# A change to a kernel

A Trainium2 kernel in raw Bass. Each change is traced through the code before it is run; then its result is given, and at the end why.

## The inputs

From the reference program:

~~~python
D_MODEL = 1024
BATCH = 1
SEQ = 1024
DEPTH = 1
DEC_BATCH = 1
DEC_SEQ = 1024
PAST_LEN = 128
D_MIX = D_MODEL
HEAD_DIM = 64
N_Q_HEADS = 8
N_KV_HEADS = 2
D_ATT = N_Q_HEADS * HEAD_DIM
D_KV = N_KV_HEADS * HEAD_DIM
D_LRU = D_MIX - D_ATT
N_LRU_BLOCKS = 8
LRU_BLOCK = D_LRU // N_LRU_BLOCKS
CONV_W = 4
CONV_PAD_LEFT = 2
LRU_C = 8.0
D_IN = D_ATT + 2 * D_KV + 2 * D_LRU
SPLITS = (D_ATT, D_ATT + D_KV, D_ATT + 2 * D_KV, D_ATT + 2 * D_KV + D_LRU)
GRID_W = 64
ROPE_THETA = 10000.0
ROPE_FREQS = HEAD_DIM // 4
Q_BLOCK = 128
N_EXPERTS = 64
TOP_K = 6
N_GROUPS = 8
TOPK_GROUPS = 4
D_EXPERT = 256
D_SHARED = 256
ROUTED_SCALE = 2.5
MOE_BLOCK = 128
N_MOD = 6
EPS = 1e-6
DN_ALPHA = (2.0 * DEPTH) ** 0.25
DN_BETA = (8.0 * DEPTH) ** -0.25
kernel_name = 'hybrid_rglru_gqa_moe_encoder'
~~~

The reference program's inputs, by name, type and shape:

~~~text
x_prompt: float32 [1, 1024, 1024]
x_sample: float32 [1, 1024, 1024]
c_prompt: float32 [1, 1024]
c_sample: float32 [1, 1024]
w_ada: float32 [1, 1024, 6144]
b_ada: float32 [1, 6144]
w_in: float32 [1, 1024, 1792]
q_norm_g: float32 [1, 64]
k_norm_g: float32 [1, 64]
conv_w: float32 [1, 4, 512]
conv_b: float32 [1, 512]
lru_wa: float32 [1, 2, 8, 64, 64]
lru_ba: float32 [1, 2, 512]
lru_wx: float32 [1, 2, 8, 64, 64]
lru_bx: float32 [1, 2, 512]
lru_lambda: float32 [1, 2, 512]
attn_out_g: float32 [1, 512]
lru_out_g: float32 [1, 512]
w_out: float32 [1, 1024, 1024]
ln1_g: float32 [1, 1024]
ln1_b: float32 [1, 1024]
w_router: float32 [1, 1024, 64]
router_bias: float32 [1, 64]
w_exp_in: float32 [1, 64, 1024, 512]
w_exp_out: float32 [1, 64, 256, 1024]
w_sh_in: float32 [1, 1024, 512]
w_sh_out: float32 [1, 256, 1024]
ln2_g: float32 [1, 1024]
ln2_b: float32 [1, 1024]
~~~

## The kernel

This version passes the check below. Parts that the changes do not touch are left out, as marked.

~~~python
from contextlib import ExitStack
import numpy as np
import concourse.bass as bass
from concourse import mybir
F32 = mybir.dt.float32
I32 = mybir.dt.int32
U32 = mybir.dt.uint32
ALU = mybir.AluOpType
ACT = mybir.ActivationFunctionType
AX = mybir.AxisListType
P = 128
D = 1024
KD = D // P
NB = 2
SEQ = 1024
T = NB * SEQ
NT = T // P
HD = 64
NQ = 8
NKV = 2
# ... lines 21 to 24 left out
KL = D_LRU // P
D_QKV = D_ATT + 2 * D_KV
D_IN = D_QKV + 2 * D_LRU
N_MOD = 6
EPS = 1e-6
ALPHA = 2.0 ** 0.25
CONV_W = 4
LRU_C = 8.0
N_EXP = 64
TOP_K = 6
N_GRP = 8
TOP_GRP = 4
D_E = 256
ROUTED_SCALE = 2.5
GRID_W = 64
RING = 4
CUMS = RING + 1 + N_EXP
ROPE_FREQS = HD // 4
def passed(eng, sem):
    eng.sem_inc(sem, 1)
class Chain:
    def __init__(self, eng, sem, trip=0, per=0, base=0):
        self.eng, self.sem, self.trip, self.per, self.base, self.n = eng, sem, trip, per, base, 0
    def __call__(self, ins):
        ins.then_inc(self.sem, 1)
        self.n += 1
        self.eng.wait_ge(self.sem, self.trip * self.per + self.base + self.n)
    def closed(self):
        assert self.n == self.per, (self.n, self.per)
def conditioning(nc, w_ada, b_ada, cT, mod_d, list_d, acc_d, u2_d):
    HALF = N_MOD * D // 2
    BANKS = HALF // 512
    used = []
    with ExitStack() as ctx:
        sb = lambda n, s, d=F32: ctx.enter_context(nc.sbuf_tensor(n, s, d))
        sem = lambda n: used.append(nc.alloc_semaphore(n)) or used[-1]
# ... lines 61 to 63 left out
        bias = sb("ada_bias", [NB, 2, HALF])
        mod = sb("ada_mod", [NB, 2, HALF])
        acc = ctx.enter_context(nc.psum_tensor("ada_acc", [P, BANKS, 512], F32))
        small_in, w_in_ring, silu_done, slot_free, half_done, acc_free, mod_done, stored = (
            sem("ada_small_in"), [sem(f"ada_w_in{r}") for r in range(RING)], sem("ada_silu"), sem("ada_slot_free"), sem("ada_half_done"),
            sem("ada_acc_free"), sem("ada_mod_done"), sem("ada_stored"))
# ... lines 70 to 72 left out
        block = ctx.enter_context(nc.Block())
        @block.gpsimd
        def _(pool):
            nc.gpsimd.memset(fill[:, :, 1:2], 0).then_inc(fills, 1)
            nc.gpsimd.iota(fill[:, :, 0:1], [[0, 4], [1, P], [0, 1]], base=T, channel_multiplier=0).then_inc(fills, 1)
            nc.gpsimd.memset(zero[:], 0.0).then_inc(fills, 1)
        @block.sync
        def _(sp):
            sp.dma_start(c[:], cT).then_inc(small_in, 16)
            for b in range(NB):
                sp.dma_start(bias[b:b + 1, :, :], b_ada.rearrange("a (h n) -> a h n", h=2)).then_inc(small_in, 16)
            with sp.Fori(0, 2) as half:
                for k in range(KD):
                    sp.wait_ge(slot_free, half * KD + (k + 1))
                    sp.dma_start(w[:, k % RING, :], w_ada[k * P:(k + 1) * P, bass.ds(half * HALF, HALF)]).then_inc(w_in_ring[k % RING], 16)
            sp.wait_ge(mod_done, 2)
            sp.dma_start(mod_d, mod[:].rearrange("b h n -> b (h n)")).then_inc(stored, 16)
            sp.wait_ge(stored, 16)
        @block.scalar
        def _(act):
            act.wait_ge(small_in, 16 * (1 + NB))
            nc.scalar.activation(sc[:], c[:], ACT.Silu).then_inc(silu_done, 1)
            act.wait_ge(fills, 3)
            lists = list_d[0:N_EXP * T, :].rearrange("(h p r) c -> h p (r c)", p=P, r=512)
            for h in range(N_EXP * T // (P * 512)):
                act.dma_start(lists[h], fill[:].rearrange("p r c -> p (r c)")).then_inc(lists_out, 16)
            act.dma_start(acc_d[T:, :], zero[:]).then_inc(lists_out, 16)
            act.dma_start(u2_d[T:, :], zero[:]).then_inc(lists_out, 16)
            act.wait_ge(lists_out, 16 * (N_EXP * T // (P * 512) + 2))
        @block.tensor
        def _(pe):
            pe.sem_inc(slot_free, RING)
            pe.wait_ge(silu_done, 1)
            with pe.Fori(0, 2) as half:
                pe.wait_ge(acc_free, half + 1)
                for k in range(KD):
                    pe.wait_ge(w_in_ring[k % RING], half * (16 * KD // RING) + 16 * (k // RING + 1))
                    for n in range(BANKS):
                        mm = nc.tensor.matmul(acc[0:NB, n, :], sc[:, k, :], w[:, k % RING, n * 512:(n + 1) * 512],
                                              start=(k == 0), stop=(k == KD - 1))
                    mm.then_inc(slot_free, 1)
        @block.vector
        def _(dve):
            dve.sem_inc(acc_free, 1)
            dve.wait_ge(small_in, 16 * (1 + NB))
            for half in range(2):
                dve.wait_ge(slot_free, RING + KD * (half + 1))
                nc.vector.tensor_tensor(mod[:, half, :].rearrange("b (n f) -> b n f", f=512), acc[0:NB, :, :],
                                        bias[:, half, :].rearrange("b (n f) -> b n f", f=512), ALU.add).then_inc(mod_done, 1)
                dve.wait_ge(mod_done, half + 1)
                dve.sem_inc(acc_free, 1)
    nc.clear_and_free_semaphores(used)
    nc.all_engine_barrier()
def input_projection(nc, x, w_in, mod_cols, rope, qk_gain, ident_d, xl_d, gl_d, keep, apart):
    GT = 4
    qT, kT, v = keep
    with ExitStack() as ctx:
        sb = lambda n, s, d=F32: ctx.enter_context(nc.sbuf_tensor(n, s, d))
        ps = lambda n, s: ctx.enter_context(nc.psum_tensor(n, s, F32))
        sem = lambda n: ctx.enter_context(nc.semaphore(n))
# ... lines 133 to 138 left out
        st = sb("ip_stats", [P, GT, 2, 6])
        mv = sb("ip_mv", [P, GT, 2])
        ve = sb("ip_ve", [P, GT])
        sd = sb("ip_sd", [P, GT])
        rstd = sb("ip_rstd", [P, GT])
# ... lines 144 to 158 left out
        const_in, w_loaded, modc_in, modc_free, x_in, x_free = (sem("ip_const_in"), sem("ip_w_loaded"), sem("ip_modc_in"),
                                                                sem("ip_modc_free"), [sem("ip_x_in0"), sem("ip_x_in1")], sem("ip_x_free"))
        scale_ready = sem("ip_scale_ready")
        var_ready, sd_ready, xn_ready = sem("ip_var_ready"), sem("ip_sd_ready"), sem("ip_xn_ready")
# ... lines 163 to 167 left out
        steps = sem("ip_dve_steps")
        block = ctx.enter_context(nc.Block())
        FEAT = 2 * KL
        @block.sync
        def _(sp):
            sp.dma_start(ident[:], ident_d).then_inc(const_in, 16)
            sp.dma_start(tab[:], rope).then_inc(const_in, 16)
            sp.dma_start(gain[:], qk_gain.partition_broadcast(P)).then_inc(const_in, 16)
            with sp.Fori(0, NB) as b:
                for h in range(2):
                    for f in range(FEAT):
                        sp.wait_ge(feat_staged, (b * 2 + h) * FEAT + (f + 3))
                        passed(sp, apart)
                        dst = (xl_d if f < KL else gl_d)[(f % KL) * P:(f % KL + 1) * P, bass.ds(b * SEQ + h * 512, 512)]
                        sp.dma_start(dst, stage[:, f % 2, :]).then_inc(stage_stored[f % 2], 16)
            for r in range(2):
                sp.wait_ge(stage_stored[r], 16 * (1 + NB * 2 * FEAT // 2))
        @block.gpsimd
        def _(pool):
            def rows(b, h):
                pool.dma_start(xg[:, h, :, :], x[bass.ds(b * SEQ + h * 512, 512), :].rearrange("(j p) d -> p j d", p=P)).then_inc(x_in[h], 16)
            rows(0, 0)
            for k in range(KD):
                pool.dma_start(w[:, k, :], w_in[k * P:(k + 1) * P, :]).then_inc(w_loaded, 16)
            with pool.Fori(0, NB) as b:
                pool.wait_ge(modc_free, b + 1)
                passed(pool, apart)
                pool.dma_start(modc[:], mod_cols[b], allow_slow_non_contiguous=True).then_inc(modc_in, 16)
                pool.wait_ge(x_free, b * 2 + 2)
                passed(pool, apart)
                rows(b, 1)
                pool.wait_ge(x_free, b * 2 + 3)
                passed(pool, apart)
                rows((b + 1) % NB, 0)
            pool.wait_ge(x_in[0], 16 * (NB + 1))
# ... lines 203 to 263 left out
        def _(act):
# ... lines 265 to 274 left out
            with act.Fori(0, NB) as b:
                act.wait_ge(scale_ready, b + 1)
                for h in range(2):
# ... lines 278 to 298 left out
                    def rot_out(j):
                        act.wait_ge(rot_mm, (b * 2 + h) * GT + (j + 1) + 2)
                        tok = bass.ds(b * SEQ + (h * GT + j) * P, P)
                        nc.scalar.activation(qT[:, :, tok], pR[:, 0, :].rearrange("p (i t) -> p i t", t=P), ACT.Copy)
                        at = bass.ds(b * 512 + j * P, P)
                        rows = slice(h * HD, (h + 1) * HD)
# ... lines 305 to 316 left out
        def _(pe):
# ... lines 318 to 361 left out
def rg_lru(nc, xl_d, gl_d, gate_w, chan, lruT, apart):
    TAPS, CB, BA, BX, LAM = 0, 4, 5, 7, 9
    with ExitStack() as ctx:
        sb = lambda n, s, d=F32: ctx.enter_context(nc.sbuf_tensor(n, s, d))
        sem = lambda n: ctx.enter_context(nc.semaphore(n))
# ... lines 367 to 384 left out
        gain2_ready, gain_ready, gelu_ready, done = sem("lru_gain2_ready"), sem("lru_gain_ready"), sem("lru_gelu_ready"), sem("lru_done")
        steps = sem("lru_dve_steps")
        block = ctx.enter_context(nc.Block())
# ... lines 388 to 399 left out
        def _(sp):
            def prep(c):
                sp.wait_ge(prep_free, c + 1)
                sp.dma_start(ch[:], chan[c]).then_inc(prep_in, 16)
                sp.dma_start(wg[:], gate_w[c]).then_inc(prep_in, 16)
                sp.dma_start(xl[:, :, 2:2 + SEQ], xl_d[bass.ds(c * P, P), :].rearrange("p (b t) -> p b t", b=NB)).then_inc(prep_in, 16)
            def gate_branch(c):
                sp.wait_ge(scan_free, c + 1)
                sp.dma_start(gl[:], gl_d[bass.ds(c * P, P), :].rearrange("p (b t) -> p b t", b=NB)).then_inc(gl_in, 16)
            prep(0)
            with sp.Fori(0, KL - 1) as c:
                prep(c + 1)
                gate_branch(c)
            gate_branch(KL - 1)
        @block.vector
        def _(dve):
# ... lines 416 to 489 left out
        def _(pe):
            pe.sem_inc(gate_read, 4)
            with pe.Fori(0, KL) as c:
                pe.wait_ge(prep_in, c * 48 + 48)
                for b in range(NB):
                    pe.wait_ge(xc_ready, c * NB + (b + 1))
                    pe.wait_ge(gate_read, (c * NB + (b + 1)) * 4)
                    for d in range(2):
                        for g in range(2):
                            for t in range(2):
                                m = nc.tensor.matmul(pg[:, d, g, t * 512:(t + 1) * 512], wg[:, 2 * d + g, :], conv_of(c, b, slice(t * 512, (t + 1) * 512)),
                                                     start=True, stop=True)
                            m.then_inc(gate_mm, 1)
        @block.scalar
        def _(act):
# ... lines 505 to 548 left out
def attention(nc, mod_d, w_out, chan_gain, consts, keep, lruT, shared, apart):
    qT, kT, v = keep
    wo, cg, cst, grow, mrow, rms = shared
    GQ = NQ // NKV
    KT = SEQ // P
# ... lines 554 to 556 left out
    with ExitStack() as ctx:
        sb = lambda n, s, d=F32: ctx.enter_context(nc.sbuf_tensor(n, s, d))
        ps = lambda n, s: ctx.enter_context(nc.psum_tensor(n, s, F32))
        sem = lambda n: used.append(nc.alloc_semaphore("at_" + n)) or used[-1]
        half = sb("at_half", [P, 2 * NT])
# ... lines 562 to 575 left out
        pX = ps("at_pX", [P, 2, 512])
# ... lines 577 to 579 left out
        const_in, wo_in, gain_in, wo_folded, mods_in, once = (sem("const_in"), sem("wo_in"), sem("gain_in"), sem("wo_folded"), sem("mods_in"),
                                                             sem("once"))
# ... lines 582 to 587 left out
        var_ready, rms_ready, steps = sem("var_ready"), sem("rms_ready"), sem("dve_steps")
        block = ctx.enter_context(nc.Block())
# ... lines 590 to 600 left out
        def _(sp):
# ... lines 602 to 618 left out
        def _(pool):
            nc.gpsimd.memset(half[:], -0.5).then_inc(once, 1)
            pool.wait_ge(once, 1)
            pool.wait_ge(var_ready, 1)
            nc.gpsimd.tensor_tensor(rms[:], var[:], half[:], ALU.pow).then_inc(rms_ready, 1)
            pool.wait_ge(rms_ready, 1)
        @block.scalar
        def _(act):
            def exps(n):
# ... lines 628 to 630 left out
                nc.scalar.activation(pr[:, n % 2, :], pS[:, n % 2, :], ACT.Exp, bias=nm[:, n % 16:n % 16 + 1],
                                     accum_out=rs[:, n % 16:n % 16 + 1]).then_inc(exp_ready, 1)
# ... lines 633 to 663 left out
        def _(dve):
# ... lines 665 to 682 left out
            def normalised(m):
                dve.wait_ge(av_mm, m + 1)
                dve.wait_ge(rr_copied, m + 1)
                heads, tok = tile_cols(m)
# ... lines 687 to 729 left out
        def _(pe):
            ident, ones = cst[:, 0, :], cst[:, 2, :]
            def scores(n):
# ... lines 733 to 738 left out
                for h in range(2):
                    rows = slice(h * HD, (h + 1) * HD)
# ... lines 741 to 751 left out
            def values(m, part):
# ... lines 753 to 757 left out
                heads, _ = tile_cols(m)
# ... lines 759 to 780 left out
            for n in range(END):
# ... lines 782 to 793 left out
                t = is_tile(n, 16)
                if t is not None:
# ... lines 796 to 802 stand in the diff
    GQ = NQ // NKV
    NX = 3
    FC = D_E // P
    KT = NT // NB
    with ExitStack() as ctx:
# ... lines 808 to 814 stand in the diff
        uT = sb("mx_uT", [P, KD, P])
# ... lines 816 to 822 stand in the diff
        mv = sb("mx_mv", [P, 2, 2])
        sm = sb("mx_sm", [P, 8])
        ez = sb("mx_ez", [P, N_EXP])
        sg = sb("mx_sg", [P, N_EXP])
        ch = sb("mx_ch", [P, N_EXP])
# ... lines 828 to 836 left out
        junk = sb("mx_junk", [P, 2, TOP_K, N_EXP])
# ... lines 838 to 847 left out
        pU = ps("mx_pU", [P, 2, 512])
# ... lines 849 to 851 left out
        LOG, RNK = 0, 64
# ... lines 853 to 864 stand in the diff
        @block.sync
# ... lines 866 to 872 stand in the diff
                    sp.wait_ge(wo_folded, c - 1)
                sp.dma_start(stg[:, c % 2, :], w_out[:, 1 - c // GQ, c % GQ, :]).then_inc(stg_in[c % 2], 16)
            sp.dma_start(tokf[:], token).then_inc(tokf_in, 16)
            load_x(0)
# ... lines 877 to 883 stand in the diff
            sp.dma_start(grow[:], mod_d[1:2, 2 * D:3 * D].partition_broadcast(P)).then_inc(grow_in, 16)
# ... lines 885 to 911 stand in the diff
            sp.wait_ge(tables_out, 32)
        @block.gpsimd
        def _(pool):
            nc.gpsimd.memset(half[:], -0.5).then_inc(once, 1)
            nc.gpsimd.memset(Msum[:], 0.0).then_inc(once, 1)
            nc.gpsimd.memset(cumi[:], 0).then_inc(once, 1)
            pool.wait_ge(once, 3)
# ... lines 919 to 932 left out
        def _(act):
# ... lines 934 to 936 left out
            for i in range(1, NT + 1):
# ... lines 938 to 942 left out
                if i > 1:
                    act.wait_ge(h_ready, i - 1)
                nc.scalar.activation(sl[:], pH[:, 0:D_E], ACT.Silu).then_inc(silu_ready, 1)
                act.wait_ge(ht_mm, i)
                if i > 1:
                    act.wait_ge(y_mm, i - 1)
                nc.scalar.activation(hT[:], pH[:, 0:FC * P].rearrange("p (c t) -> p c t", t=P), ACT.Copy).then_inc(ht_copied, 1)
                act.wait_ge(log_mm, i)
# ... lines 951 to 960 stand in the diff
            step = Chain(dve, steps)
            dve.wait_ge(once, 3)
# ... lines 963 to 965 left out
            def add_lru(i):
                z = xt[:, i % NX, :]
                dve.wait_ge(pl_mm, i + 1)
                dve.wait_ge(x_in[i % NX], 16 * (i // NX + 1))
                nc.vector.scalar_tensor_tensor(z, pL[:].rearrange("p a f -> p (a f)"), rms[:, NT + i:NT + i + 1], z, ALU.mult, ALU.add).then_inc(l_added, 1)
            def add_att(i):
                z = xt[:, i % NX, :]
                dve.wait_ge(pa_mm, i + 1)
# ... lines 974 to 979 stand in the diff
                    dve.wait_ge(grow_in, 16)
                dve.wait_ge(stg_in[c % 2], 16 * (c // 2 + 1))
                dve.wait_ge(pa_mm if w == 0 else pl_mm, KT)
                nc.vector.scalar_tensor_tensor(wo[:, w, j, :], stg[:, c % 2, :], cg[:, w, j:j + 1], grow[:], ALU.mult, ALU.mult).then_inc(wo_folded, 1)
            def stats(z, which, eps, var_col, done):
# ... lines 985 to 990 left out
            def norms(i):
# ... lines 992 to 996 left out
                dve.wait_ge(rstd1, i + 1)
                nc.vector.scalar_tensor_tensor(z, z, sm[:, R1:R1 + 1], ln[:, 1, :], ALU.mult, ALU.add).then_inc(x1_ready, 1)
                dve.wait_ge(x1_ready, i + 1)
                stats(z, 1, EPS, V2, var2)
                if i >= 2:
# ... lines 1002 to 1007 stand in the diff
                dve.wait_ge(silu_ready, i + 1)
                nc.vector.tensor_tensor(hg[:], sl[:], pH[:, D_E:2 * D_E], ALU.mult).then_inc(h_ready, 1)
# ... lines 1010 to 1080 left out
            for i in range(NT + 2):
                if i < NT:
                    add_lru(i)
                if i == KT - 1:
                    for c in range(GQ):
                        fold(c)
                if 1 <= i <= NT:
                    gate(i - 1)
# ... lines 1089 to 1094 stand in the diff
                if i >= 2:
                    ranks(i - 2)
# ... lines 1097 to 1100 left out
        def _(pe):
# ... lines 1102 to 1107 left out
            for i in range(NT + 2):
                if i < NT:
                    if i:
                        pe.wait_ge(l_added, i)
                    if i == KT:
                        pe.wait_ge(wo_folded, GQ)
                    project(pL, 1, lruT, i, 0)
                    project(pL, 1, lruT, i, 1).then_inc(pl_mm, 1)
# ... lines 1116 to 1122 stand in the diff
                if i < NT:
                    if i:
                        pe.wait_ge(a_added, i)
                    if i == KT:
                        pe.wait_ge(wo_folded, 2 * GQ)
                    project(pA, 0, attT, i, 0)
                if 1 <= i <= NT:
                    pe.wait_ge(ut_copied, i)
# ... lines 1131 to 1137 stand in the diff
                    m.then_inc(h_mm, 1)
                if i < NT:
                    project(pA, 0, attT, i, 1).then_inc(pa_mm, 1)
                if 1 <= i <= NT:
                    pe.wait_ge(h_ready, i)
# ... lines 1143 to 1145 left out
                    if i > 1:
                        pe.wait_ge(ez_ready, i - 1)
                    if i > 2:
                        pe.wait_ge(slots_ready, i - 2)
                    for k in range(KD):
# ... lines 1151 to 1159 stand in the diff
                    pe.wait_ge(ez_ready, min(i, NT))
                    if i > 2:
                        pe.wait_ge(slots_ready, i - 2)
                    nc.tensor.matmul(pB[:, RNK:RNK + N_EXP], tri, M[:], start=True, stop=False)
# ... lines 1164 to 1170 stand in the diff
        sb = lambda n, s, d=F32: ctx.enter_context(nc.sbuf_tensor(n, s, d))
        ps = lambda n, s: ctx.enter_context(nc.psum_tensor(n, s, F32))
        sem = lambda n: ctx.enter_context(nc.semaphore("ex_" + n))
        wi = sb("ex_wi", [P, RING, KD, FH])
        wo = sb("ex_wo", [P, RING, FC, D])
# ... lines 1176 to 1179 left out
        tok = sb("ex_tok", [P, 2 * P], I32)
        wgt = sb("ex_wgt", [P, 2 * P])
        gidx = sb("ex_gidx", [P, 1], I32)
        sidx = sb("ex_sidx", [P, 1], I32)
        xg = sb("ex_xg", [P, D])
        xT = sb("ex_xT", [P, KD, P])
        sl = sb("ex_silu", [P, D_E])
# ... lines 1187 to 1192 stand in the diff
        pY = ps("ex_pY", [P, 2, 512])
        const_in, raw_in, tokf_ready, entries_mm, entries_ready = (sem("const_in"), sem("raw_in"), sem("tokf_ready"),
# ... lines 1195 to 1203 stand in the diff
            return eng.value_load(count_d[:, RING + N_EXP:RING + N_EXP + 1], min_val=N_EXP, max_val=MAXB)
        @block.sync
        def _(sp):
# ... lines 1207 to 1212 stand in the diff
            with sp.Fori(0, N_EXP // RING) as q:
                for r in range(RING):
                    done = sp.value_load(count_d[:, bass.ds(q * RING + (r + 1), 1)], min_val=0, max_val=MAXB)
                    sp.wait_ge(y_mm, done + 1)
                    load(r, w_exp_in[bass.ds(q * RING + r, 1)].rearrange("a (k p) f -> p (a k) f", p=P),
                         w_exp_out[bass.ds(q * RING + r, 1)].rearrange("a (c p) d -> p (a c) d", p=P))
                    sp.wait_ge(w_in[(r - 1) % RING], q * 32 + 32)
                    sp.sem_inc(w_ready, 1)
            sp.wait_ge(w_in[RING - 1], (N_EXP // RING + 1) * 32)
            sp.sem_inc(w_ready, 1)
        @block.gpsimd
        def _(pool):
# ... lines 1225 to 1230 left out
            def gather(b, first=False):
# ... lines 1232 to 1235 left out
                nc.gpsimd.tensor_copy(gidx[:], tok[:, bass.ds(b, 1)]).then_inc(gidx_ready, 1)
                pool.wait_ge(gidx_ready, b + 1)
                passed(pool, apart)
                nc.gpsimd.indirect_dma_start(xg[:], None, u2_d, bass.IndirectOffsetOnAxis(ap=gidx[:].bitcast(U32), axis=0)).then_inc(gathered, 16)
            for b in range(4):
                gather(b, b == 0)
# ... lines 1242 to 1249 stand in the diff
                gather(b + 4)
                pool.wait_ge(scattered, b * 16 + 16)
                pool.sem_inc(y_free, 1)
            pool.wait_ge(gathered, n * 16 + 64)
            passed(pool, apart)
            pool.wait_ge(scattered, n * 16)
        @block.scalar
        def _(act):
# ... lines 1258 to 1270 left out
            with act.Fori(0, n) as b:
                act.wait_ge(h_ready, b + 1)
                silu(b + 1)
# ... lines 1274 to 1282 stand in the diff
            def copy_x(b):
                dve.wait_ge(x_mm, b + 2)
                dve.wait_ge(h_mm, b + 1)
                nc.vector.tensor_copy(xT[:, 4:8, :], pX[:, 1, :].rearrange("p (k t) -> p k t", t=P)).then_inc(x1_copied, 1)
            def gate(b):
                dve.wait_ge(silu_ready, b + 1)
                nc.vector.tensor_tensor(hg[:], sl[:], pH[:, D_E:FH], ALU.mult).then_inc(h_ready, 1)
# ... lines 1290 to 1296 stand in the diff
            with dve.Fori(0, n) as b:
# ... lines 1298 to 1314 stand in the diff
                m = nc.tensor.transpose(pX[:, 1, c * P:(c + 1) * P], raw[:, c, :, 1].bitcast(F32), ident[:])
            m.then_inc(entries_mm, 1)
            pe.wait_ge(tokf_ready, 1)
            for c in range(2):
                m = nc.tensor.transpose(pX[:, 0, c * P:(c + 1) * P], tokf[:, c, :], ident[:])
# ... lines 1320 to 1344 left out
            with pe.Fori(0, n) as b:
                ahead = expert_of(b + 1)
                pe.wait_ge(h_ready, b + 1)
                first(b + 1, ahead)
                for c in range(FC):
                    m = nc.tensor.transpose(pG[:, c * P:(c + 1) * P], hg[:, c * P:(c + 1) * P], ident[:])
                m.then_inc(g_mm, 1)
# ... lines 1352 to 1359 stand in the diff
                        m = nc.tensor.matmul(pY[:, h, :], hT[:, c, :], wo[:, bass.ds(slot, 1), c, h * 512:(h + 1) * 512].rearrange("p a d -> p (a d)"),
                                             start=(c == 0), stop=(c == FC - 1))
# ... lines 1362 to 1457 stand in the diff
    shared = ExitStack()
    apart = shared.enter_context(nc.semaphore("apart"))
    with ExitStack() as ctx:
        sb = lambda n, s, d=F32: ctx.enter_context(nc.sbuf_tensor(n, s, d))
        keep = qT, kT, v = (sb("qT", [P, NQ // NKV, T]), sb("kT", [P, NKV, T // 2]), sb("v", [P, NT, NKV * HD]))
        mod_cols = mod_d.rearrange("b (m k p) -> b p m k", k=KD, p=P)[:, :, 0:2, :]
        input_projection(nc, a["x"], a["w_in"], mod_cols, a["rope"], a["qk_gain"], a["consts"][:, 0, :], xl_d, gl_d, keep, apart)
        lruT = sb("lruT", [P, KL, T])
        rg_lru(nc, xl_d, gl_d, a["gate_w"], a["chan"], lruT, apart)
        wo, cg, cst, grow, mrow, rms = (sb("mx_wo", [P, 2, NQ // NKV, D]), sb("mx_cg", [P, 2, NQ // NKV]), sb("mx_cst", [P, 3, P]), sb("mx_grow", [P, D]),
# ... lines 1468 to 1476 stand in the diff
    inv = np.float32(10000.0) ** (-np.arange(ROPE_FREQS, dtype=np.float32) / ROPE_FREQS)
    ang = np.stack([(t // GRID_W)[:, None] * inv, (t % GRID_W)[:, None] * inv], axis=1).astype(np.float32)
    cos = np.repeat(np.cos(ang)[:, :, None], 2, axis=2).reshape(SEQ, HD)
    sin = np.stack([-np.sin(ang), np.sin(ang)], axis=2).reshape(SEQ, HD)
    return np.ascontiguousarray(np.stack([cos, sin], 1).reshape(SEQ // P, P, 2, HD).transpose(1, 0, 2, 3).astype(np.float32))
def layout(i):
    w = {k: np.asarray(v)[0] for k, v in i.items() if not k.startswith(("x_", "c_"))}
    G = NQ // NKV
# ... lines 1485 to 1520 left out
~~~

## The check

Each version is built for the chip and then run in the instruction-level simulator with its race detector on. The run must end, and the outputs must be finite and agree with the reference within bounds. A version can fail by a data race, a semaphore race, a deadlock, NaN or inf, wrong values, a read of memory that it has not written, or a refusal by the build. The simulator fills memory that was never written with NaN and refuses most reads of bytes that still belong to an earlier tile. The race detector takes semaphore waits and drains, with what follows from them, as order. Queue order serves between TensorE's matmuls and transposes, except in the row-tile case below; on another engine it does not order a compute instruction's write after an earlier compute instruction's read, whatever the distance. It also counts as data races, when nothing orders them, two engines on one PSUM bank and 32-partition quadrant, reads included; two matmuls from different row tiles of one tiling mode into one bank and quadrant; and two Pool instructions in which different Q7 cores both read or both write the same 16 partitions, the cores being counted from each operand's start partition. A wait on an engine's compute instruction covers its earlier compute instructions. Most reads of SBUF or PSUM bytes last written under another tensor's name are refused, padding included.

## Change 1, to the kernel above

~~~diff
--- before.py
+++ after.py
@@ -796,7 +796,7 @@
                     square_sum(0, asum, asum_ready, t, ssa_mm, min(2 * t + 3, GROUPS))
     nc.clear_and_free_semaphores(used)
     nc.all_engine_barrier()
-def mixing(nc, x, mod_d, w_out, weights, shared, keep, lruT, x1_d, u2_d, route, apart):
+def mixing(nc, x, mod_d, w_out, weights, shared, keep, lruT, u2_d, route, apart):
     wo, cg, cst, grow, mrow, rms = shared
     w_router, w_sh_in, w_sh_out, router_bias, ln1_rows, iota_d, token = weights
     list_d, acc_d, count_d, block_d = route
@@ -808,7 +808,7 @@
         sb = lambda n, s, d=F32: ctx.enter_context(nc.sbuf_tensor(n, s, d))
         ps = lambda n, s: ctx.enter_context(nc.psum_tensor(n, s, F32))
         sem = lambda n: ctx.enter_context(nc.semaphore("mx_" + n))
-        wr, wsi, wso = sb("mx_wr", [P, KD, N_EXP]), sb("mx_wsi", [P, KD, 2 * D_E]), sb("mx_wso", [P, D_E // P, D])
+        wr, wsi, wso = sb("mx_wr", [P, KD, N_EXP]), sb("mx_wsi", [P, KD, 2 * D_E]), sb("mx_wso", [P, NB, D_E // P, D])
         rb, ln, iota, tokf = sb("mx_rb", [P, N_EXP]), sb("mx_ln", [P, 2, D]), sb("mx_iota", [P, N_EXP]), sb("mx_tokf", [P, 1])
         attT, stg, ut = keep[0], keep[1], keep[2][:].rearrange("p (s n) d -> p s (n d)", s=2)
         xt = sb("mx_x", [P, NX, D])
@@ -816,7 +816,7 @@
         sl = sb("mx_silu", [P, D_E])
         hg = sb("mx_h", [P, D_E])
         hT = sb("mx_hT", [P, FC, P])
-        y = sb("mx_y", [P, D])
+        g2 = sb("mx_g2", [P, D])
         half = sb("mx_half", [P, 1])
         dummy = sb("mx_dummy", [P, 1])
         st = sb("mx_st", [P, 2, 6])
@@ -853,12 +853,12 @@
         once, x_in, stg_in, wo_folded = sem("once"), [sem(f"x_in{s}") for s in range(NX)], [sem("stg_in0"), sem("stg_in1")], sem("wo_folded")
         grow_in, tokf_in, ln_in, w_in, r_in = sem("grow_in"), sem("tokf_in"), sem("ln_in"), sem("w_in"), sem("r_in")
         pl_mm, pa_mm, l_added, a_added = sem("pl_mm"), sem("pa_mm"), sem("l_added"), sem("a_added")
-        var1, rstd1, x1_ready, x1_stored, var2, rstd2, u2_ready, u2_stored = (
-            sem("var1"), sem("rstd1"), sem("x1_ready"), [sem(f"x1_stored{s}") for s in range(NX)], sem("var2"), sem("rstd2"), sem("u2_ready"),
+        var1, rstd1, x1_ready, z_stored, var2, rstd2, u2_ready, u2_stored = (
+            sem("var1"), sem("rstd1"), sem("x1_ready"), [sem(f"z_stored{s}") for s in range(NX)], sem("var2"), sem("rstd2"), sem("u2_ready"),
             [sem("u2_stored0"), sem("u2_stored1")])
         ut_mm, ut_copied, h_mm, silu_ready, h_ready, ht_mm, ht_copied = (sem("ut_mm"), sem("ut_copied"), sem("h_mm"), sem("silu_ready"), sem("h_ready"),
                                                                         sem("ht_mm"), sem("ht_copied"))
-        log_mm, ez_ready, y_mm, y_ready, y_stored = sem("log_mm"), sem("ez_ready"), sem("y_mm"), sem("y_ready"), sem("y_stored")
+        log_mm, ez_ready, y_mm, z_ready, g2_in, wso_folded = sem("log_mm"), sem("ez_ready"), sem("y_mm"), sem("z_ready"), sem("g2_in"), sem("wso_folded")
         m_ready, rank_mm, slots_ready, listed = sem("m_ready"), sem("rank_mm"), sem("slots_ready"), sem("listed")
         count_mm, tables_ready, tables_out, steps, tok0_ready = sem("count_mm"), sem("tables_ready"), sem("tables_out"), sem("dve_steps"), sem("tok0_ready")
         block = ctx.enter_context(nc.Block())
@@ -866,7 +866,7 @@
         def _(sp):
             def load_x(t):
                 if t >= NX:
-                    sp.wait_ge(x1_stored[t % NX], 16 * (t // NX))
+                    sp.wait_ge(z_stored[t % NX], 16 * (t // NX))
                 sp.dma_start(xt[:, t % NX, :], x[t * P:(t + 1) * P, :]).then_inc(x_in[t % NX], 16)
             def load_wo(c):
                 if c >= 2:
@@ -877,7 +877,10 @@
             sp.dma_start(ln[:], ln1_rows.partition_broadcast(P)).then_inc(ln_in, 16)
             load_x(1)
             sp.dma_start(wsi[:], w_sh_in.rearrange("(k p) f -> p k f", p=P)).then_inc(w_in, 16)
-            sp.dma_start(wso[:], w_sh_out.rearrange("(c p) d -> p c d", p=P)).then_inc(w_in, 16)
+            gate2 = lambda b: mod_d[b:b + 1, 5 * D:6 * D].partition_broadcast(P)
+            for b in range(NB):
+                sp.dma_start(wso[:, b, :, :], w_sh_out.rearrange("(c p) d -> p c d", p=P)).then_inc(w_in, 16)
+            sp.dma_start(g2[:], gate2(0)).then_inc(g2_in, 16)
             for dst, src in ((wr[:], w_router), (rb[:], router_bias.partition_broadcast(P)), (iota[:], iota_d.partition_broadcast(P))):
                 sp.dma_start(dst, src).then_inc(r_in, 16)
             load_x(2)
@@ -885,27 +888,27 @@
             load_wo(0)
             load_wo(1)
             for i in range(NT + 1):
+                if i == 1:
+                    sp.wait_ge(wso_folded, FC)
+                    sp.dma_start(g2[:], gate2(1)).then_inc(g2_in, 16)
                 if i == KT - 1:
                     for c in range(2, 6):
                         load_wo(c)
                 if i:
-                    sp.wait_ge(y_ready, i)
-                    sp.dma_start(acc_d[(i - 1) * P:i * P, :], y[:]).then_inc(y_stored, 16)
+                    sp.wait_ge(z_ready, i)
+                    sp.dma_start(acc_d[(i - 1) * P:i * P, :], xt[:, (i - 1) % NX, :]).then_inc(z_stored[(i - 1) % NX], 16)
                 if i < NT:
-                    sp.wait_ge(x1_ready, i + 1)
-                    sp.dma_start(x1_d[i * P:(i + 1) * P, :], xt[:, i % NX, :]).then_inc(x1_stored[i % NX], 16)
                     sp.wait_ge(u2_ready, i + 1)
                     sp.dma_start(u2_d[i * P:(i + 1) * P, :], ut[:, i % 2, :]).then_inc(u2_stored[i % 2], 16)
                     if i == KT - 1:
                         load_wo(6)
                         load_wo(7)
-                    if i + NX < NT:
-                        load_x(i + NX)
+                    if i and i + 2 < NT:
+                        load_x(i + 2)
             for s in range(NX):
-                sp.wait_ge(x1_stored[s], 16 * ((NT - 1 - s) // NX + 1))
+                sp.wait_ge(z_stored[s], 16 * ((NT - 1 - s) // NX + 1))
             for s in range(2):
                 sp.wait_ge(u2_stored[s], 16 * NT // 2)
-            sp.wait_ge(y_stored, 16 * NT)
             sp.wait_ge(tables_ready, 4)
             sp.dma_start(count_d, cumi[0:1, :]).then_inc(tables_out, 16)
             sp.dma_start(block_d.rearrange("a (c p) -> p (a c)", p=P), blk[:], allow_slow_non_contiguous=True).then_inc(tables_out, 16)
@@ -951,10 +954,6 @@
                 if i > 1:
                     act.wait_ge(m_ready, i - 1)
                 nc.scalar.activation(ez[:], pB[:, LOG:LOG + N_EXP], ACT.Exp, scale=-1.0).then_inc(ez_ready, 1)
-                act.wait_ge(y_mm, i)
-                if i > 1:
-                    act.wait_ge(y_stored, 16 * (i - 1))
-                nc.scalar.activation(y[:], pU[:].rearrange("p a f -> p (a f)"), ACT.Copy).then_inc(y_ready, 1)
                 silu_table()
         @block.vector
         def _(dve):
@@ -974,6 +973,16 @@
                 dve.wait_ge(l_added, i + 1)
                 nc.vector.scalar_tensor_tensor(z, pA[:].rearrange("p a f -> p (a f)"), rms[:, i:i + 1], z, ALU.mult, ALU.add).then_inc(a_added, 1)
                 dve.wait_ge(a_added, i + 1)
+            def add_shared(i):
+                z = xt[:, i % NX, :]
+                dve.wait_ge(y_mm, i + 1)
+                nc.vector.scalar_tensor_tensor(z, z, ALPHA, pU[:].rearrange("p a f -> p (a f)"), ALU.mult, ALU.add).then_inc(z_ready, 1)
+            def fold_shared(b):
+                if b == 0:
+                    dve.wait_ge(w_in, 48)
+                dve.wait_ge(g2_in, 16 * (b + 1))
+                for c in range(FC):
+                    nc.vector.tensor_tensor(wso[:, b, c, :], wso[:, b, c, :], g2[:], ALU.mult).then_inc(wso_folded, 1)
             def fold(c):
                 w, j = 1 - c // GQ, c % GQ
                 if c == 0:
@@ -1002,6 +1011,8 @@
                     dve.wait_ge(u2_stored[i % 2], 16 * (i // 2))
                     dve.wait_ge(ut_mm, i - 1)
                 step(nc.vector.scalar_tensor_tensor(u, z, mv[:, 1, 0:1], mrow[:, i // KT, 1, :], ALU.subtract, ALU.mult))
+                if i:
+                    add_shared(i - 1)
                 dve.wait_ge(rstd2, i + 1)
                 nc.vector.scalar_tensor_tensor(u, u, sm[:, R2:R2 + 1], mrow[:, i // KT, 0, :], ALU.mult, ALU.add).then_inc(u2_ready, 1)
             def gate(i):
@@ -1089,6 +1100,10 @@
                 if i < NT:
                     add_att(i)
                     norms(i)
+                elif i == NT:
+                    add_shared(NT - 1)
+                if i == 0 or i == 2:
+                    fold_shared(i // 2)
                 if i == KT - 1:
                     for c in range(GQ, 2 * GQ):
                         fold(c)
@@ -1116,7 +1131,7 @@
                 if 1 <= i <= NT:
                     pe.wait_ge(u2_ready, i)
                     if i > 1:
-                        pe.wait_ge(y_ready, i - 1)
+                        pe.wait_ge(z_ready, i - 1)
                     for k in range(KD):
                         m = nc.tensor.transpose(pU[:, k // 4, (k % 4) * P:(k % 4 + 1) * P], ut[:, (i - 1) % 2, k * P:(k + 1) * P], ident)
                     m.then_inc(ut_mm, 1)
@@ -1131,7 +1146,7 @@
                     if i > 1:
                         pe.wait_ge(ht_copied, i - 1)
                     else:
-                        pe.wait_ge(w_in, 32)
+                        pe.wait_ge(w_in, 48)
                         pe.wait_ge(r_in, 48)
                     for k in range(KD):
                         m = nc.tensor.matmul(pH[:], uT[:, k, :], wsi[:, k, :], start=(k == 0), stop=(k == KD - 1))
@@ -1151,9 +1166,10 @@
                         m = nc.tensor.matmul(pB[:, LOG:LOG + N_EXP], uT[:, k, :], wr[:, k, :], start=(k == 0), stop=(k == KD - 1))
                     m.then_inc(log_mm, 1)
                     pe.wait_ge(ht_copied, i)
+                    pe.wait_ge(wso_folded, FC * ((i - 1) // KT + 1))
                     for h in range(2):
                         for c in range(FC):
-                            m = nc.tensor.matmul(pU[:, h, :], hT[:, c, :], wso[:, c, h * 512:(h + 1) * 512], start=(c == 0), stop=(c == FC - 1))
+                            m = nc.tensor.matmul(pU[:, h, :], hT[:, c, :], wso[:, (i - 1) // KT, c, h * 512:(h + 1) * 512], start=(c == 0), stop=(c == FC - 1))
                     m.then_inc(y_mm, 1)
                 if i >= 2:
                     pe.wait_ge(m_ready, i - 1)
@@ -1164,7 +1180,7 @@
                     nc.tensor.matmul(pB[:, RNK:RNK + N_EXP], ones, Msum[:], start=False, stop=True).then_inc(rank_mm, 1)
             pe.wait_ge(slots_ready, NT)
             nc.tensor.matmul(pB[:, RNK:RNK + N_EXP], ones, Msum[:], start=True, stop=True).then_inc(count_mm, 1)
-def experts(nc, u2_d, list_d, acc_d, count_d, block_d, w_exp_in, w_exp_out, ident_d, apart):
+def experts(nc, mod_d, u2_d, list_d, acc_d, count_d, block_d, w_exp_in, w_exp_out, ident_d, apart):
     FH = 2 * D_E
     FC = D_E // P
     with ExitStack() as ctx:
@@ -1187,6 +1203,9 @@
         hg = sb("ex_h", [P, D_E])
         hT = sb("ex_hT", [P, FC, P])
         y = sb("ex_y", [P, D])
+        g2 = sb("ex_g2", [P, NB, D])
+        second = sb("ex_second", [P, 2 * P])
+        G = sb("ex_G", [P, D])
         pX = ps("ex_pX", [P, 2, 512])
         pH = ps("ex_pH", [P, 512])
         pG = ps("ex_pG", [P, 512])
@@ -1195,9 +1214,10 @@
                                                                            sem("entries_mm"), sem("entries_ready"))
         gidx_ready, gathered, sidx_ready, scattered, y_free = sem("gidx_ready"), sem("gathered"), sem("sidx_ready"), sem("scattered"), sem("y_free")
         w_in, w_ready = [sem(f"w_in{r}") for r in range(RING)], sem("w_ready")
-        x_mm, x0_copied, x1_copied, h_mm, silu_ready, h_ready, g_mm, g_copied, y_mm, y0_ready, y1_ready = (
+        gate_in, gate_diff, gate_ready = sem("gate_in"), sem("gate_diff"), sem("gate_ready")
+        x_mm, x0_copied, x1_copied, h_mm, silu_ready, h_ready, g_mm, g_copied, y_mm, y_ready = (
             sem("x_mm"), sem("x0_copied"), sem("x1_copied"), sem("h_mm"), sem("silu_ready"), sem("h_ready"), sem("g_mm"), sem("g_copied"),
-            sem("y_mm"), sem("y0_ready"), sem("y1_ready"))
+            sem("y_mm"), sem("y_ready"))
         block = ctx.enter_context(nc.Block())
         MAXB = N_EXP + T * TOP_K // P
         def total(eng):
@@ -1207,6 +1227,8 @@
             sp.sem_inc(w_in[RING - 1], 32)
             sp.dma_start(brow[:], block_d[:, 0:2 * P].rearrange("a (c p) -> p (a c)", p=P), allow_slow_non_contiguous=True).then_inc(const_in, 16)
             sp.dma_start(ident[:], ident_d).then_inc(const_in, 16)
+            for b in range(NB):
+                sp.dma_start(g2[:, b, :], mod_d[b:b + 1, 5 * D:6 * D].partition_broadcast(P)).then_inc(gate_in, 16)
             def load(r, src_in, src_out):
                 sp.dma_start(wi[:, r, :, :], src_in).then_inc(w_in[r], 16)
                 sp.dma_start(wo[:, r, :, :], src_out).then_inc(w_in[r], 16)
@@ -1242,8 +1264,7 @@
             with pool.Fori(0, n) as b:
                 nc.gpsimd.tensor_copy(sidx[:], tok[:, bass.ds(b, 1)]).then_inc(sidx_ready, 1)
                 pool.wait_ge(sidx_ready, b + 1)
-                pool.wait_ge(y0_ready, b + 2)
-                pool.wait_ge(y1_ready, b + 2)
+                pool.wait_ge(y_ready, b + 2)
                 passed(pool, apart)
                 nc.gpsimd.indirect_dma_start(acc_d, bass.IndirectOffsetOnAxis(ap=sidx[:].bitcast(U32), axis=0), y[:], None,
                                              compute_op=ALU.add).then_inc(scattered, 16)
@@ -1274,9 +1295,6 @@
                 act.wait_ge(g_mm, b + 1)
                 nc.scalar.activation(hT[:], pG[:, 0:FC * P].rearrange("p (c t) -> p c t", t=P), ACT.Copy).then_inc(g_copied, 1)
                 copy_x(b + 2)
-                act.wait_ge(y_mm, b + 2)
-                act.wait_ge(y_free, b + 1)
-                nc.scalar.activation(y[:, 0:512], pY[:, 0, :], ACT.Copy, scale=wgt[:, bass.ds(b, 1)]).then_inc(y0_ready, 1)
         @block.vector
         def _(dve):
             n = total(dve)
@@ -1290,7 +1308,12 @@
             dve.wait_ge(raw_in, 32)
             nc.vector.tensor_copy(tokf[:], raw[:, :, :, 0]).then_inc(tokf_ready, 1)
             dve.wait_ge(entries_mm, 2)
+            nc.vector.tensor_scalar(second[:], pX[:, 0, 0:2 * P], float(SEQ) - 0.5, None, ALU.is_ge)
             nc.vector.tensor_copy(tok[:], pX[:, 0, 0:2 * P]).then_inc(entries_ready, 1)
+            dve.wait_ge(gate_in, 32)
+            nc.vector.tensor_tensor(g2[:, 1, :], g2[:, 1, :], g2[:, 0, :], ALU.subtract).then_inc(gate_diff, 1)
+            dve.wait_ge(gate_diff, 1)
+            dve.wait_ge(entries_ready, 2)
             copy_x(0)
             gate(0)
             copy_x(1)
@@ -1298,17 +1321,19 @@
                 dve.wait_ge(g_mm, b + 1)
                 gate(b + 1)
                 copy_x(b + 2)
+                dve.wait_ge(y_ready, b + 1)
+                nc.vector.scalar_tensor_tensor(G[:], g2[:, 1, :], second[:, bass.ds(b, 1)], g2[:, 0, :], ALU.mult, ALU.add).then_inc(gate_ready, 1)
                 dve.wait_ge(y_mm, b + 2)
                 dve.wait_ge(y_free, b + 1)
-                nc.vector.tensor_scalar(y[:, 512:], pY[:, 1, :], wgt[:, bass.ds(b, 1)], None, ALU.mult).then_inc(y1_ready, 1)
+                dve.wait_ge(gate_ready, b + 1)
+                nc.vector.scalar_tensor_tensor(y[:], pY[:].rearrange("p a f -> p (a f)"), wgt[:, bass.ds(b, 1)], G[:], ALU.mult, ALU.mult).then_inc(y_ready, 1)
         @block.tensor
         def _(pe):
             pe.sem_inc(x_mm, 1)
             pe.sem_inc(h_mm, 1)
             pe.sem_inc(y_mm, 1)
             pe.sem_inc(y_free, 1)
-            pe.sem_inc(y0_ready, 1)
-            pe.sem_inc(y1_ready, 1)
+            pe.sem_inc(y_ready, 1)
             pe.wait_ge(const_in, 32)
             pe.wait_ge(raw_in, 32)
             for c in range(2):
@@ -1352,8 +1377,7 @@
                 transpose_x(b + 2)
                 now = expert_of(b)
                 pe.wait_ge(g_copied, b + 1)
-                pe.wait_ge(y0_ready, b + 1)
-                pe.wait_ge(y1_ready, b + 1)
+                pe.wait_ge(y_ready, b + 1)
                 slot = now % RING
                 for h in range(2):
                     for c in range(FC):
@@ -1362,96 +1386,76 @@
                 m.then_inc(y_mm, 1)
             pe.wait_ge(gathered, n * 16 + 48)
             pe.sem_inc(x_mm, 1)
-def output(nc, x1_d, acc_d, mod_d, ln2_rows, y_d, apart):
+def output(nc, acc_d, ln2_rows, y_d, apart):
     with ExitStack() as ctx:
         sb = lambda n, s, d=F32: ctx.enter_context(nc.sbuf_tensor(n, s, d))
         sem = lambda n: ctx.enter_context(nc.semaphore("out_" + n))
-        NBUF = 8
         ln = sb("out_ln", [P, 2, D])
-        gate = sb("out_gate", [P, NB, D])
         half = sb("out_half", [P, 1])
-        x1 = sb("out_x1", [P, NBUF, D])
-        ac = sb("out_acc", [P, NBUF, D])
-        st = sb("out_st", [P, NBUF, 2, 6])
-        mv = sb("out_mv", [P, NBUF, 2])
-        ve = sb("out_ve", [P, NBUF])
-        rstd = sb("out_rstd", [P, NBUF])
-        nmr = sb("out_nmr", [P, NBUF])
-        const_in, once, gated, var_ready, rstd_ready, nmr_ready, normed, scaled, done, steps = (
-            sem("const_in"), sem("once"), sem("gated"), sem("var_ready"), sem("rstd_ready"), sem("nmr_ready"), sem("normed"), sem("scaled"), sem("done"),
-            sem("steps"))
-        loaded, stored = [sem(f"loaded{i}") for i in range(NBUF)], [sem(f"stored{i}") for i in range(NBUF)]
+        z = sb("out_z", [P, NT, D])
+        junk = sb("out_junk", [P, 2, D])
+        total = sb("out_total", [P, NT])
+        nmu = sb("out_nmu", [P, NT])
+        sqs = sb("out_sqs", [P, NT])
+        ve = sb("out_ve", [P, NT])
+        rstd = sb("out_rstd", [P, NT])
+        ln_in, once, summed, mean_ready, squared, var_ready, rstd_ready, centred, done, stored = (
+            sem("ln_in"), sem("once"), sem("summed"), sem("mean_ready"), sem("squared"), sem("var_ready"), sem("rstd_ready"), sem("centred"), sem("done"),
+            sem("stored"))
+        loaded = [sem(f"loaded{t}") for t in range(NT)]
         block = ctx.enter_context(nc.Block())
-        GB = NT // NB // NBUF
         @block.sync
         def _(sp):
-            sp.dma_start(ln[:], ln2_rows.partition_broadcast(P)).then_inc(const_in, 16)
-            sp.dma_start(gate[:], mod_d[:, (N_MOD - 1) * D:].partition_broadcast(P)).then_inc(const_in, 16)
-            for i in range(NBUF):
-                sp.sem_inc(stored[i], 16)
-            with sp.Fori(0, NT // NBUF) as g:
-                for i in range(NBUF):
-                    sp.wait_ge(stored[i], g * 16 + 16)
-                    tok = bass.ds(g * NBUF * P + i * P, P)
-                    sp.dma_start(ac[:, i, :], acc_d[tok, :]).then_inc(loaded[i], 16)
-                    sp.dma_start(x1[:, i, :], x1_d[tok, :]).then_inc(loaded[i], 16)
+            for t in range(NT):
+                if t == 1:
+                    sp.dma_start(ln[:], ln2_rows.partition_broadcast(P)).then_inc(ln_in, 16)
+                sp.dma_start(z[:, t, :], acc_d[t * P:(t + 1) * P, :]).then_inc(loaded[t], 16)
+            for t in range(NT):
+                sp.wait_ge(done, t + 1)
+                sp.dma_start(y_d[t * P:(t + 1) * P, :], z[:, t, :]).then_inc(stored, 16)
+            sp.wait_ge(stored, 16 * NT)
         @block.gpsimd
         def _(pool):
             nc.gpsimd.memset(half[:], -0.5).then_inc(once, 1)
             pool.wait_ge(once, 1)
-            pool.wait_ge(const_in, 32)
-            with pool.Fori(0, NT // NBUF) as g:
-                for i in range(NBUF + 1):
-                    if i < NBUF:
-                        pool.wait_ge(loaded[i], g * 32 + 32)
-                        passed(pool, apart)
-                        nc.gpsimd.tensor_tensor(ac[:, i, :], ac[:, i, :], gate[:, bass.ds(g // GB, 1), :].rearrange("p a d -> p (a d)"), ALU.mult).then_inc(gated, 1)
-                    if i:
-                        pool.wait_ge(var_ready, g * NBUF + i)
-                        nc.gpsimd.tensor_tensor(rstd[:, i - 1:i], ve[:, i - 1:i], half[:], ALU.pow).then_inc(rstd_ready, 1)
+            for t in range(NT):
+                pool.wait_ge(var_ready, t + 1)
+                nc.gpsimd.tensor_tensor(rstd[:, t:t + 1], ve[:, t:t + 1], half[:], ALU.pow).then_inc(rstd_ready, 1)
+        @block.scalar
+        def _(act):
+            def total_of(t):
+                act.wait_ge(loaded[t], 16)
+                if t:
+                    act.wait_ge(summed, t)
+                nc.scalar.activation(junk[:, 0, :], z[:, t, :], ACT.Copy, accum_out=total[:, t:t + 1]).then_inc(summed, 1)
+            total_of(0)
+            for t in range(NT):
+                if t + 1 < NT:
+                    total_of(t + 1)
+                act.wait_ge(summed, t + 1)
+                nc.scalar.activation(nmu[:, t:t + 1], total[:, t:t + 1], ACT.Copy, scale=-1.0 / D).then_inc(mean_ready, 1)
+                act.wait_ge(mean_ready, t + 1)
+                if t:
+                    act.wait_ge(squared, t)
+                nc.scalar.activation(junk[:, 1, :], z[:, t, :], ACT.Square, bias=nmu[:, t:t + 1], accum_out=sqs[:, t:t + 1]).then_inc(squared, 1)
         @block.vector
         def _(dve):
-            dve.wait_ge(const_in, 32)
-            with dve.Fori(0, NT // NBUF) as g:
-                step = Chain(dve, steps, g, NBUF * 3)
-                for i in range(NBUF + 1):
-                    if i < NBUF:
-                        n = g * NBUF + (i + 1)
-                        dve.wait_ge(loaded[i], g * 32 + 32)
-                        dve.wait_ge(gated, n)
-                        step(nc.vector.scalar_tensor_tensor(x1[:, i, :], x1[:, i, :], ALPHA, ac[:, i, :], ALU.mult, ALU.add))
-                        for c in range(2):
-                            s = nc.vector.bn_stats(st[:, i, c, :], x1[:, i, c * 512:(c + 1) * 512])
-                        step(s)
-                        passed(dve, apart)
-                        step(nc.vector.bn_aggr(mv[:, i, :], st[:, i, :, :].rearrange("p a s -> p (a s)")))
-                        nc.vector.tensor_scalar(ve[:, i:i + 1], mv[:, i, 1:2], EPS, None, ALU.add).then_inc(var_ready, 1)
-                    if i:
-                        dve.wait_ge(normed, n - 1 if i < NBUF else n)
-                        nc.vector.tensor_tensor(x1[:, i - 1, :], x1[:, i - 1, :], ln[:, 0, :], ALU.mult).then_inc(scaled, 1)
-                        dve.wait_ge(scaled, n - 1 if i < NBUF else n)
-                        nc.vector.tensor_tensor(x1[:, i - 1, :], x1[:, i - 1, :], ln[:, 1, :], ALU.add).then_inc(done, 1)
-                    if i < NBUF:
-                        dve.wait_ge(rstd_ready, n)
-                        nc.vector.scalar_tensor_tensor(nmr[:, i:i + 1], mv[:, i, 0:1], -1.0, rstd[:, i:i + 1], ALU.mult, ALU.mult).then_inc(nmr_ready, 1)
-                step.closed()
-        @block.scalar
-        def _(act):
-            with act.Fori(0, NT // NBUF) as g:
-                for i in range(NBUF + 1):
-                    n = g * NBUF + (i + 1)
-                    if i < NBUF:
-                        act.wait_ge(nmr_ready, n)
-                        nc.scalar.activation(x1[:, i, :], x1[:, i, :], ACT.Identity, bias=nmr[:, i:i + 1], scale=rstd[:, i:i + 1]).then_inc(normed, 1)
-                    if i:
-                        act.wait_ge(done, n - 1)
-                        act.dma_start(y_d[bass.ds(g * NBUF * P + (i - 1) * P, P), :], x1[:, i - 1, :]).then_inc(stored[i - 1], 16)
-            for i in range(NBUF):
-                act.wait_ge(stored[i], 16 * (NT // NBUF + 1))
+            dve.wait_ge(ln_in, 16)
+            def variance(t):
+                dve.wait_ge(squared, t + 1)
+                nc.vector.tensor_scalar(ve[:, t:t + 1], sqs[:, t:t + 1], 1.0 / D, EPS, ALU.mult, ALU.add).then_inc(var_ready, 1)
+            variance(0)
+            for t in range(NT):
+                nc.vector.scalar_tensor_tensor(z[:, t, :], z[:, t, :], nmu[:, t:t + 1], ln[:, 0, :], ALU.add, ALU.mult).then_inc(centred, 1)
+                dve.wait_ge(centred, t + 1)
+                dve.wait_ge(rstd_ready, t + 1)
+                nc.vector.scalar_tensor_tensor(z[:, t, :], z[:, t, :], rstd[:, t:t + 1], ln[:, 1, :], ALU.mult, ALU.add).then_inc(done, 1)
+                if t + 1 < NT:
+                    variance(t + 1)
 def program(nc, a, scratch, y_d):
     mod_d = scratch("s_mod", (NB, N_MOD * D), F32)
     xl_d, gl_d = scratch("s_xl", (D_LRU, T), F32), scratch("s_gl", (D_LRU, T), F32)
-    x1_d, u2_d, acc_d = scratch("s_x1", (T, D), F32), scratch("s_u2", (T + P, D), F32), scratch("s_acc", (T + P, D), F32)
+    u2_d, acc_d = scratch("s_u2", (T + P, D), F32), scratch("s_acc", (T + P, D), F32)
     list_d = scratch("s_list", (N_EXP * T, 2), I32)
     count_d, block_d = scratch("s_count", (1, CUMS), I32), scratch("s_block", (1, 4 * P), I32)
     conditioning(nc, a["w_ada"], a["b_ada"], a["cT"], mod_d, list_d, acc_d, u2_d)
@@ -1468,9 +1472,9 @@
                                         sb("mx_mrow", [P, NB, 2, D]), sb("mx_rms", [P, 2 * NT]))
         attention(nc, mod_d, a["w_out"], a["chan_gain"], a["consts"], keep, lruT, (wo, cg, cst, grow, mrow, rms), apart)
         rows = (a["w_router"], a["w_sh_in"], a["w_sh_out"], a["router_bias"], a["ln1"], a["iota"], a["token"])
-        mixing(nc, a["x"], mod_d, a["w_out"], rows, (wo, cg, cst, grow, mrow, rms), keep, lruT, x1_d, u2_d, (list_d, acc_d, count_d, block_d), apart)
-    experts(nc, u2_d, list_d, acc_d, count_d, block_d, a["w_exp_in"], a["w_exp_out"], a["consts"][:, 0, :], apart)
-    output(nc, x1_d, acc_d, mod_d, a["ln2"], y_d, apart)
+        mixing(nc, a["x"], mod_d, a["w_out"], rows, (wo, cg, cst, grow, mrow, rms), keep, lruT, u2_d, (list_d, acc_d, count_d, block_d), apart)
+    experts(nc, mod_d, u2_d, list_d, acc_d, count_d, block_d, a["w_exp_in"], a["w_exp_out"], a["consts"][:, 0, :], apart)
+    output(nc, acc_d, a["ln2"], y_d, apart)
     shared.close()
 def rope_tables():
     t = np.arange(SEQ)
~~~

### Trace

1. The hunks in order.
 - `mixing` signature drops `x1_d`.
 - `wso` gains an `NB` axis, `mx_y` becomes `mx_g2`.
 - Semaphores: `x1_stored` becomes `z_stored`, `y_ready`/`y_stored` become `z_ready`, `g2_in`, `wso_folded`.
 - SP in mixing: two `wso` loads, `g2` loads, `acc_d` stored from `xt`, `load_x(i + 2)`.
 - ACT loses the `pU` to `y` copy.
 - DVE gains `add_shared` and `fold_shared`.
 - PE waits for `z_ready`, `w_in` 48 and `wso_folded`, and indexes `wso` by batch.
 - `experts` gains `g2`, `second`, `G`, and one DVE write of `y` under `y_ready`.
 - `output` is rewritten with 16 resident tiles. `program` follows the signatures.

2. Shared fold. Is `g2` complete, and is it overwritten too early? SP sends `g2` batch 0 (`g2_in` 16). DVE at i=0 runs `fold_shared(0)` after `w_in` 48, which is `wsi` plus two `wso` copies, and after `g2_in` 16. It writes `wso[:,0,0]` and `wso[:,0,1]`; `wso_folded` reaches 2. SP at i=1 waits for `wso_folded` FC=2 before reloading `g2`, so the reads are over. At i=2 `fold_shared(1)` waits for `g2_in` 32 and brings the count to 4. PE tiles 1..8 wait for 2, tiles 9..16 for 4, matching slots 0 and 1. While PE reads slot 0, DVE writes slot 1, other bytes.

3. Can the i=1 reload deadlock? SP issues it before waiting for `z_ready` 1. DVE i=0 needs no SP step beyond the initial loads. It does not.

4. `add_shared(i-1)` sits inside `norms(i)` and waits for `y_mm` i. Does PE reach that? PE iteration i waits for `u2_ready` i from `norms(i-1)`, `z_ready` i-1 from the same `norms(i-1)`, `h_ready` i and the gate work from `gate(i-1)`, and `slots_ready` i-2 from `ranks(i-3)`. All precede `norms(i)` on DVE. At i=1: `wso_folded` 2 came in DVE i=0, so `y_mm` 1 arrives. At i=8 the waits are 8, 7, 8 and 6, all earlier. At i=16 the `elif` calls `add_shared(15)`, and PE needs `z_ready` 15 from `norms(15)`. No cycle.

5. PSUM `pU`: two banks shared by PE, ACT and DVE. PE transposes after `z_ready` i-1, so DVE has finished. ACT copies to `uT` after `ut_mm`; PE waits for `ut_copied` before the shared product; DVE reads after `y_mm` i. The next transpose waits for `z_ready` i. No pair overlaps. `add_shared` has one PSUM tensor and one SBUF tensor, with scalar immediate ALPHA; the Trainium skill's PSUM page allows one PSUM tensor input on VectorE.

6. The removed ACT waits were `y_mm` i and `y_stored`. Does `hT` still have cover? `act.wait_ge(y_mm, i - 1)` remains before its write. `uT` is rewritten after `ut_mm` i, which PE issues after its matmuls of tile i-1. `pH` is still guarded by `ht_copied`.

7. `xt` slots. `add_shared(i-1)` overwrites z of slot (i-1)%3. Its last readers are the stats and the first `u` instruction of `norms(i-1)`, which `step` waited for. SP stores after `z_ready` i, then at i=1 `load_x(3)` waits for `z_stored[0]` >= 16, issued just before. Middle trip i=7 loads tile 9 after `z_stored[0]` 48: stores of 0, 3, 6 give 48. The last load is i=13, tile 15, slot 0, 80 from tiles 0,3,6,9,12. Tiles 3..15 are all covered. Final counts are 6, 5, 5, which match.

8. `load_wo` at i=7: `load_wo(5)` waits for `wo_folded` 4, that is `fold(3)`. DVE does folds 0..3 before `norms(7)`. `load_wo(6)` waits for 5, after `norms(7)`, and SP has already received `u2_ready` 8. It proceeds.

9. Space in mixing grows 8 KiB per partition. Visible: 32+8+8+32 for q, k, v, lru; 32+4+16+1.5 for `wo`, `grow`, `mrow`, `cst`: 133.5 KiB plus 160 bytes for `cg` and `rms`. Mixing itself: 2+16+16+8+0.5+12+4+3+4+3+0.75, about 69.25. That is close to 203 of about 208 KiB. The declarations of lines 828 to 836 and 838 to 847 are left out, so the total cannot be formed. This stays an open risk, not a finding.

10. Experts, setup. `second` reads `pX` bank 0 after `entries_mm` 2, before the `tok` copy whose `entries_ready` increment covers it. The threshold 1023.5 gives 0 for batch 0 and 1 for tokens from 1024; padding rows also give 1, finite. `gate_in` 32 covers both `g2` rows, and the in-place difference is closed by `gate_diff` 1. Does `entries_ready` reach 2? The second increment, presumably beside `wgt`, is in lines left out; no printed line contradicts it.

11. Experts, loop. PE seeds `y_ready` to 1. Trip 0: G is written after 1; y after `y_mm` 2, `y_free` 1, `gate_ready` 1; `y_ready` becomes 2, on which Pool scatters. Trip 5: G waits for 6, the completion of y in trip 4, its last reader. PE overwrites `pY` only after `y_ready` b+1. The last trip n-1 waits for n and makes n+1, as Pool expects. The `y` write waits for the preceding scatter through `y_free`. ACT rewrites `hT` after `g_mm` b+1, issued by PE after the product of trip b-1; TensorE matmuls complete in program order.

12. Values. `acc_d` now starts as ALPHA·x1 + gate·shared, and routed rows add weight·gate·expert. The old result was ALPHA·x1 + gate·(sum), with the same columns 5D:6D. Equal up to rounding.

13. Output. ACT `total_of` waits for its own load and for the preceding `summed`, so `junk[:,0]` has no overlap. `nmu` waits for `summed` t+1, Square for `mean_ready` and `squared` t. At t=0, 7 and 15 these are 1, 8 and 16. DVE modifies z[t] only after `squared` t+1, which covers ACT's reads of z and the write of `nmu`, and, through ACT, the load. Pool's `rstd` follows `var_ready` t+1. The second DVE pass waits for `centred` and `rstd_ready`; the store waits for `done`. Variance is the mean of squares about the mean plus EPS, and the formula is right. z takes 64 KiB, junk 8 and ln 8: room. The DVE queue order `variance(t+1)` after z[t] needs only ACT, so no cycle.

14. The weighing: no printed line gives a race, a cycle or a wrong value. The riskiest new access is `add_shared` overwriting the residual and reading `pU`, closed by `y_mm` i+1 before it and `z_ready` before the next transpose. The remaining doubt is the SBUF total and unseen uses of removed names. The forecast is a pass.

Verdict before the run: it passes the check (chance of passing: 79 in 100).

### Result

The version passed the check.

## Why change 1 passed

A near version failed with a data race:

~~~text
RaceCondition: Single-core race (core 0)
WRITE(ex_G) without proper synchronization with prior op READ(ex_G) which is DVE instruction #1845, but this WRITE is only synchronized with DVE instructions through #1844.
Prior Instruction I-11425 : DVE TensorScalarPtr out=[dt.float32@ex_y_set:[[1024, 128], [1, 1024]]] in=[dt.float32@ex_pY_set:[[1024, 128], [1, 1024]], dt.float32@ex_wgt_set:R[DVE_tmp_11426][[256, 128], [1, 1]], dt.float32@ex_G_set:[[1024, 128], [1, 1024]]] op0=AluOpType.mult reverse0=False op1=AluOpType.mult reverse1=False apply_transpose=False is_tensor_scalar_addr=False is_scalar_tensor_tensor=True is_tensor_tensor_scan=False negate_second_output=False  update:S[ex_y_ready]++1
[cut]
~~~

From that version to this one:

~~~diff
--- before.py
+++ after.py
@@ -1322,4 +1322,5 @@
                 gate(b + 1)
                 copy_x(b + 2)
+                dve.wait_ge(y_ready, b + 1)
                 nc.vector.scalar_tensor_tensor(G[:], g2[:, 1, :], second[:, bass.ds(b, 1)], g2[:, 0, :], ALU.mult, ALU.add).then_inc(gate_ready, 1)
                 dve.wait_ge(y_mm, b + 2)
@@ -1393,5 +1394,5 @@
         half = sb("out_half", [P, 1])
         z = sb("out_z", [P, NT, D])
-        junk = sb("out_junk", [P, D])
+        junk = sb("out_junk", [P, 2, D])
         total = sb("out_total", [P, NT])
         nmu = sb("out_nmu", [P, NT])
@@ -1423,11 +1424,19 @@
         @block.scalar
         def _(act):
+            def total_of(t):
+                act.wait_ge(loaded[t], 16)
+                if t:
+                    act.wait_ge(summed, t)
+                nc.scalar.activation(junk[:, 0, :], z[:, t, :], ACT.Copy, accum_out=total[:, t:t + 1]).then_inc(summed, 1)
+            total_of(0)
             for t in range(NT):
-                act.wait_ge(loaded[t], 16)
-                nc.scalar.activation(junk[:], z[:, t, :], ACT.Copy, accum_out=total[:, t:t + 1]).then_inc(summed, 1)
+                if t + 1 < NT:
+                    total_of(t + 1)
                 act.wait_ge(summed, t + 1)
                 nc.scalar.activation(nmu[:, t:t + 1], total[:, t:t + 1], ACT.Copy, scale=-1.0 / D).then_inc(mean_ready, 1)
                 act.wait_ge(mean_ready, t + 1)
-                nc.scalar.activation(junk[:], z[:, t, :], ACT.Square, bias=nmu[:, t:t + 1], accum_out=sqs[:, t:t + 1]).then_inc(squared, 1)
+                if t:
+                    act.wait_ge(squared, t)
+                nc.scalar.activation(junk[:, 1, :], z[:, t, :], ACT.Square, bias=nmu[:, t:t + 1], accum_out=sqs[:, t:t + 1]).then_inc(squared, 1)
         @block.vector
         def _(dve):
~~~

The easiest place to break is the reuse of the single buffer `G` in the experts' VectorE loop. Trip b writes `G`, then the `y` instruction reads it. Trip b+1 writes it again.

The near version lacked `dve.wait_ge(y_ready, b + 1)` before the write. Its message names WRITE(`ex_G`) against the earlier READ in #1845, the instruction that updates `ex_y_ready`, with order only through #1844. That is likely the preceding `G` write, which `gate_ready` had covered.

The other waits do not reach that read. In trip b, PE reaches `g_mm` b+1 having waited only for `y_ready` b, which is the `y` of trip b-2. `y_mm` b+2 does follow PE's wait for `y_ready` b+1, but VectorE waits for it only after writing `G`.

With the seed of 1, `y_ready` b+1 is the completion of `y` in trip b-1, so the added line closes the reuse.

The deciding rule is the check's: queue order outside TensorE does not order a compute instruction's write after an earlier compute instruction's read. The Trainium skill's VectorE page describes a pipeline drain after each instruction and reports stale reads for a read after a write with no wait, but it does not settle a write after a read, so harm on a chip is not shown.

The `junk` and ScalarE edits also differ. The message does not name them, and a version without only those was not run.

The trace in hindsight. The forecast was right. Step 11 decided it: it names `y` of trip 4 as the last reader of `G` and `y_ready` 6 (seed 1 plus five trips, 0 to 4) as the wait.

Step 13 is false in one count: "At t=0, 7 and 15 these are 1, 8 and 16" includes the wait `squared` t, which is absent at t=0 and is 7 and 15 afterwards.

Steps 5 and 6 rest partly on left-out ScalarE lines for the `uT` copy, and step 10 guesses where the second `entries_ready` increment stands. The pass settles that the count reaches 2 and that step 9's open space total, about 203 KiB visible, fits the build.

To carry over. When a loop gains a single-buffered temporary on VectorE, check that the next trip's write waits for the completion of its last reader, since a wait on the temporary's own producer does not cover that reader.
